# A change to a kernel

A Trainium2 kernel in raw Bass. Each change is traced through the code before it is run; then its result is given, and at the end why.

## The inputs

From the reference program:

~~~python
D_MODEL = 1024
BATCH = 1
SEQ = 128
DEPTH = 1
DEC_BATCH = 1
DEC_SEQ = 128
PAST_LEN = 128
GRID_W = 64
N_HEADS = 8
HEAD_K = D_MODEL // N_HEADS
HEAD_V = D_MODEL // N_HEADS
HGRN_K = N_HEADS * HEAD_K
HGRN_V = N_HEADS * HEAD_V
CHUNK = 16
CONV_DIM = D_MODEL // 2
CONV_WIDTH = 31
N_EXPERTS = 64
N_GROUPS = 8
TOPK_GROUPS = 4
TOP_K = 8
EXPERT_FF = 256
SHARED_FF = 256
ROUTED_SCALE = 2.5
N_MOD = 6
EPS = 1e-6
IN_COLS = 3 * HGRN_K + 2 * HGRN_V + 2 * CONV_DIM + 2 * D_MODEL
kernel_name = 'hybrid_hgrn2_conformer_moe_prefix_diffusion'
_drawn_inputs = setup_inputs
def setup_inputs(seed: int = 0) -> dict:
    key = jax.random.key(seed)
    ks = jax.random.split(key, 32)
    def nrm(k, shape, scale):
        return jax.random.normal(k, shape, jnp.float32) * scale
    d = D_MODEL
    return {
        'x_prompt': nrm(ks[0], (BATCH, SEQ, d), 1.0),
        'x_sample': nrm(ks[1], (DEC_BATCH, DEC_SEQ, d), 1.0),
        'state_hgrn': nrm(ks[2], (DEC_BATCH, DEPTH, 2, N_HEADS, HEAD_K, HEAD_V), 0.3),
        'c': nrm(ks[3], (DEC_BATCH, d), 1.0),
        'c_ctx': nrm(ks[4], (d,), 1.0),
        'w_ada': nrm(ks[5], (DEPTH, d, N_MOD * d), 0.5 * d ** -0.5),
        'b_ada': nrm(ks[6], (DEPTH, N_MOD * d), 0.02),
        'norm1_g': 1.0 + nrm(ks[7], (DEPTH, d), 0.02),
        'w_in': nrm(ks[8], (DEPTH, d, IN_COLS), d ** -0.5),
        'hgrn_lb_logits': nrm(ks[9], (DEPTH, 2, HGRN_K), 0.5),
        'hgrn_norm_g': 1.0 + nrm(ks[10], (DEPTH, HGRN_V), 0.02),
        'w_proj_hgrn': nrm(ks[11], (DEPTH, HGRN_V, d), HGRN_V ** -0.5),
        'conv_dw_w': nrm(ks[12], (DEPTH, CONV_WIDTH, CONV_DIM), CONV_WIDTH ** -0.5),
        'conv_dw_b': nrm(ks[13], (DEPTH, CONV_DIM), 0.02),
        'conv_norm_g': 1.0 + nrm(ks[14], (DEPTH, CONV_DIM), 0.02),
        'conv_norm_b': nrm(ks[15], (DEPTH, CONV_DIM), 0.02),
        'w_proj_conv': nrm(ks[16], (DEPTH, CONV_DIM, d), CONV_DIM ** -0.5),
        'w_out': nrm(ks[17], (DEPTH, d, d), d ** -0.5),
        'norm2_g': 1.0 + nrm(ks[18], (DEPTH, d), 0.02),
        'w_router': nrm(ks[19], (DEPTH, d, N_EXPERTS), d ** -0.5),
        'router_bias': nrm(ks[20], (DEPTH, N_EXPERTS), 0.01),
        'w_expert_gate_up': nrm(ks[21], (DEPTH, N_EXPERTS, d, 2 * EXPERT_FF), d ** -0.5),
        'w_expert_down': nrm(ks[22], (DEPTH, N_EXPERTS, EXPERT_FF, d), EXPERT_FF ** -0.5),
        'w_shared_gate_up': nrm(ks[23], (DEPTH, d, 2 * SHARED_FF), d ** -0.5),
        'w_shared_down': nrm(ks[24], (DEPTH, SHARED_FF, d), SHARED_FF ** -0.5),
        'final_norm_g': 1.0 + nrm(ks[25], (d,), 0.02),
    }
def setup_inputs(seed=0):
    import zlib
    import numpy as np
    out = dict(_drawn_inputs(seed))
    spreads = {}
    factors = {'state_hgrn': 8.0,
     'norm1_g': 2.875,
     'hgrn_norm_g': 6.231,
     'conv_dw_b': 19.177,
     'conv_norm_g': 29.614,
     'conv_norm_b': 37.912,
     'final_norm_g': 7.965,
     'norm2_g': 4.464,
     'router_bias': 3.184}
    for name, (base, spread) in spreads.items():
        noise = np.random.default_rng([zlib.crc32(name.encode()), seed]).standard_normal(out[name].shape)
        drawn = base * np.exp(spread * noise) if base else spread * noise
        out[name] = jnp.asarray(drawn.astype(out[name].dtype))
    for name, factor in factors.items():
        out[name] = (out[name] * factor).astype(out[name].dtype)
    return out
~~~

## The kernel

This version passes the check below. Parts that the changes do not touch are left out, as marked.

~~~python
from contextlib import ExitStack
import concourse.bass as bass
from concourse import mybir
from concourse.alu_op_type import AluOpType as ALU
ACT = mybir.ActivationFunctionType
F32 = mybir.dt.float32
F32R = mybir.dt.float32r
I32 = mybir.dt.int32
U32 = mybir.dt.uint32
AX = mybir.AxisListType.X
P = 128
D = 1024
KD = D // P
NS = 2
T = NS * P
H = 8
NE = 64
# ... lines 18 to 20 left out
EPS = 1e-6
# ... lines 22 to 27 left out
FIXED, WIDE, MIDDLE, NARROW = 6, 3, 25, 30
FIRST_FIXED = NE - FIXED
RANKED = NE - FIXED
# ... lines 31 to 40 left out
NR = RANKED + NX
# ... lines 42 to 50 left out
for n_step, n_items in enumerate(ITEMS_OF):
# ... lines 52 to 56 left out
    for n_part in range(3):
# ... lines 58 to 64 stand in the diff
assert len(RANK_OF) == RANKED and len(CHUNK_NO) == 3 * NE + 3 and len(PLACES) == NCHUNK
# ... lines 66 to 70 left out
C_ECOL = C_LT + 64
C_SUM = C_ECOL + 1
C_KEY = C_SUM + NS
C_KEYCOL = C_KEY + NE
C_ALL = C_KEYCOL + 1
# ... lines 76 to 81 left out
M_SH1, M_SC1, M_GT1, M_SH2, M_SC2, M_GT2 = 0, 8, 16, 24, 32, 40
# ... lines 83 to 86 left out
        self.eng, self.sem, self.n = eng, sem, 0
# ... lines 88 to 93 left out
    def step(self, instruction):
        self.mark(instruction)
        self.wait()
def build(nc, A, outs):
    y_prompt, y_sample, new_state = outs
    ctx = ExitStack()
    with ctx:
        def at(name, kb, shape, dt=F32):
            return nc.alloc_sbuf_tensor_at(name, shape, dt, offset=BASE + int(kb * KB))
        def sem(name):
            return ctx.enter_context(nc.semaphore(name))
# ... lines 105 to 109 left out
        x_t = at("x_t", 96, [P, KD, T])
        h_t = at("h_t", 104, [P, KD, T])
        qk = at("qk", 112, [P, 4, 16 * P])
        xn = at("xn", 128, [P, NS, D])
# ... lines 114 to 122 left out
        s0 = at("s0", 168, [P, 16, P])
# ... lines 124 to 132 stand in the diff
        tmp = at("tmp", 185, [P, 2, 512])
        consts = at("consts", 189, [P, C_ALL])
        vec = at("vec", 194.5, [P, P])
        small = at("small", 195, [P, 256])
        ones = at("ones", 196, [P, P])
# ... lines 138 to 149 left out
        shift_row = at("shift_row", 128, [P, NS, D])
# ... lines 151 to 166 left out
        e_row = at("e_row", 196.5, [P, NR + 4], I32)
# ... lines 168 to 171 left out
        inv2 = at("inv2", 180, [P, T])
# ... lines 173 to 179 stand in the diff
        rt = at("rt", 197, [P, 2048])
        def pb(name):
            return ctx.enter_context(nc.psum_tensor(name, [P, 512], F32))
        bank = [pb(f"bank{i}") for i in range(8)]
# ... lines 184 to 188 left out
        gain2 = sm(32, 16)
# ... lines 190 to 199 left out
        ms2 = sm(152, 2)
# ... lines 201 to 203 left out
        u1_bias = sm(168, 8)
        ssqf = sm(156, 2)
# ... lines 206 to 213 stand in the diff
        own_dve, own_act = sem("own_dve"), sem("own_act")
        vec_ready, vec_copied = sem("vec_ready"), sem("vec_copied")
        ssq_ready, rms_ready = sem("ssq_ready"), sem("rms_ready")
        s_pad, part_ready, part_copied = sem("pad_zeroed"), sem("ada_partial"), sem("ada_partial_copied")
        c_sig, c_silu = sem("c_sig"), sem("c_silu")
        xn_done = sem("xn_done")
        mod_ready, mod_done = sem("mod_ready"), sem("mod_done")
        proj_ready = sem("proj_ready")
        act_evac, dve_evac = sem("act_evac"), sem("dve_evac")
        h1_hi_done, h1_lo_done = sem("h1_hi_done"), sem("h1_lo_done")
        w_hi_done, w_lo_done, w_used = sem("w_hi_done"), sem("w_lo_done"), sem("w_even_parts_used")
# ... lines 225 to 231 left out
        o_ready, o_copied, osq_ready = sem("o_ready"), sem("o_copied"), sem("o_ssq_ready")
        oms_done, orms_done = sem("o_ms_done"), sem("o_rms_done")
        odiag_done, ob_ready, ob_used = sem("o_diag_done"), sem("o_bcast_ready"), sem("o_normed")
# ... lines 235 to 244 stand in the diff
        lg_ready, lg_sig, lg_mask = sem("logits_ready"), sem("scores_done"), sem("mask_done")
        shared_done = sem("shared_down_done")
        s_x1_kept, s_x1_back = sem("x1_stored"), sem("x1_loaded")
        sq_summed, x1_ready, x1_copied = sem("x1_squares_summed"), sem("x1_by_token_ready"), sem("x1_by_token_copied")
        g2_ready, g2_evac = sem("gate2_ready"), sem("gate2_evac")
        s_g2_kept, s_g2_back = sem("gate2_stored"), sem("gate2_loaded")
        cnt_ready, nx_done, end_ready, oh_done = map(sem, ("count_ready", "nx_done", "end_ready", "onehot_done"))
        pt1_ready, pt1_copied = sem("post_ready"), sem("post_copied")
        hot_done, order_ready, order_done = sem("ranked_onehot_done"), sem("expert_order_ready"), sem("expert_order_done")
        weights_done = sem("fixed_weights_done")
        items_ready, items_done = sem("items_ready"), sem("items_done")
        built, ga_ready, ga_evac, gbk_ready, gbk_evac = map(sem, ("built", "gather_a", "gather_a_evac", "gather_b", "gather_b_evac"))
# ... lines 257 to 267 left out
        for half in range(2):
# ... lines 269 to 277 left out
        split = ["u2", "q0", "zf0", "zb0", "q1", "zf1", "zb1"]
        apart = len(split)
        split += ["v0", "v1", "og0", "og1", "ga0", "ga1", "gb0", "gb1", "ph0", "ph1", "wo0", "wo1"]
        number = {name: n for n, (name, _) in enumerate(blocks)}
# ... lines 282 to 288 left out
        in_place = [[name for name, _ in blocks if place[name] == i] for i in range(4)]
# ... lines 290 to 300 stand in the diff
        def tile_of(name):
            src = blocks[number[name]][1]
            k, n = src.shape[1], src.shape[2]
            return ring[place[name]][:, 0:k * n].rearrange("p (k c) -> p k c", k=k)
# ... lines 305 to 334 left out
        def fill_bank(name, j=0):
            return bank[fill_no[name, j] % 4]
        def released(eng, name):
            if name in split[:apart]:
                eng.wait_ge(w_lo_done, 4 * split.index(name) + 4)
# ... lines 340 to 346 stand in the diff
        def evacuated(eng, name, j=0):
            eng.wait_ge(fills[fill_no[name, j]][2], fills[fill_no[name, j]][3])
        def filled(eng, name, j=0):
            eng.wait_ge(proj_ready, fill_no[name, j] + 1)
# ... lines 351 to 377 left out
        mask = r(NS * NE).rearrange("p (s e) -> p s e", s=NS)
# ... lines 379 to 381 left out
        posm = r(NS * NE).rearrange("p (s e) -> p s e", s=NS)
# ... lines 383 to 395 left out
        first_gather_bank = (bank[4], bank[6], bank[7], bank[0])
# ... lines 397 to 409 left out
        loads_small = [(by_row(A["c_ctx"]), rows[R_C:R_C + 8, :]), (by_row(A["c"][0]), rows[R_C + 8:R_C + 16, :]),
                       (by_row(A["b_ada"][0]), rows[R_BADA:R_BADA + 48, :]), (by_row(A["norm1_g"][0]), rows[R_G1:R_G1 + 8, :]),
                       (by_row(A["norm2_g"][0]), rows[R_G2:R_G2 + 8, :]), (by_row(A["hgrn_norm_g"][0]), rows[R_HG:R_HG + 8, :]),
                       (A["hgrn_lb_logits"][0].rearrange("a (k p) -> (a k) p", p=P), rows[R_LB:R_LB + 16, :]),
                       (by_row(A["conv_dw_b"][0]), rows[R_DWB:R_DWB + 4, :]), (by_row(A["conv_norm_g"][0]), rows[R_CNG:R_CNG + 4, :]),
                       (by_row(A["conv_norm_b"][0]), rows[R_CNB:R_CNB + 4, :]),
# ... lines 416 to 418 left out
        def _(sp):
            def load_block(name):
                before = in_place[place[name]].index(name) - 1
# ... lines 422 to 433 stand in the diff
            sp.dma_start(s0[:, :, :], A["state_hgrn"][0, 0].rearrange("a h k v -> k (a h) v")).then_inc(s_s0, 16)
            released(sp, "pc")
            sp.dma_start(w_r[:, :, :], A["w_router"][0].rearrange("(k p) e -> p k e", p=P)).then_inc(s_wr, 16)
# ... lines 437 to 449 left out
            def mod_row(m, s):
                return A["mod_rows"].rearrange("(k s) (m c) -> s m k c", s=NS, m=2)[s:s + 1, m].broadcast_to([P, KD, P])
            for number in range(NCHUNK):
                if number == 3:
# ... lines 454 to 460 stand in the diff
                    load_block("wo1")
                    released(sp, "ph1")
# ... lines 463 to 473 stand in the diff
# ... lines 474 to 537 left out
        def _(pool):
# ... lines 539 to 544 stand in the diff
# ... lines 545 to 568 left out
            for j in (1, 2):
                pool.wait_ge(x1_sq, j + 1)
                first = tmp[:, 0, :] if j == 1 else sq_sum[:, :]
# ... lines 572 to 578 stand in the diff
                rsqrt(rmsf[:, s:s + 1], ssqf[:, s:s + 1], 1).then_inc(f_rms, 1)
# ... lines 580 to 589 stand in the diff
                act.wait_ge(part_ready, j + 1)
# ... lines 591 to 600 stand in the diff
                                     ACT.Copy).then_inc(act_evac, 1)
# ... lines 602 to 612 left out
            def split_hi(n, quarters):
                loaded(act, split[n])
                for q in quarters:
                    if n not in (0, apart + 1):
                        if split[n - 1][0] == "v" and q < 2:
                            act.wait_ge(w_used, used_by[n - 1] + 1)
                        elif split[n - 1][0] == "v":
                            filled(act, split[n - 1], 1)
                        elif q % 2:
                            filled(act, split[n - 1], q // 2)
                        else:
                            act.wait_ge(w_used, used_by[n - 1] + 1 + q // 2)
                    nc.scalar.activation(part_hi(n, q), tile_of(split[n])[:, :, q * P:(q + 1) * P], ACT.Copy).then_inc(w_hi_done, 1)
# ... lines 626 to 634 left out
            act.wait_ge(mod_done, 4)
            for k in range(KD):
# ... lines 637 to 643 stand in the diff
            act.wait_ge(mod_ready, ada_after["u1"] + 1)
# ... lines 645 to 766 left out
            act.wait_ge(b_ready, 2)
            nc.scalar.activation(b_row[:, :], bank[6][:, 0:NS * NE], ACT.Copy).then_inc(b_copied, 1)
            act.wait_ge(ob_ready, 4)
# ... lines 770 to 779 stand in the diff
            act.wait_ge(inv_rms2_done, 1)
            for s in range(NS):
                nc.scalar.activation(diag_inv[:, s * P:(s + 1) * P], ident, ACT.Copy, scale=inv_rms2[:, s:s + 1]).then_inc(diag_inv_done, 1)
# ... lines 783 to 788 left out
            def gathered(part, n, src=bank[0]):
                act.wait_ge(ga_ready, n)
                nc.scalar.activation(xg[:, 2 * part:2 * part + 2, :].rearrange("p k n -> p (k n)"), src[:, :], ACT.Copy).then_inc(ga_evac, 1)
# ... lines 792 to 831 left out
        def _(dve):
# ... lines 833 to 851 left out
            def modulation(j0, j1, ready, n):
                dve.wait_ge(mod_ready, ready)
                for s in range(NS):
                    last = V.tensor_tensor(mod_v[:, j0:j1, s], bank[7][:, 256 + 2 * j0:256 + 2 * j1].rearrange("p (j s) -> p j s", s=NS)[:, :, s],
                                           vec[:, R_BADA + j0:R_BADA + j1], ALU.add)
                    last.then_inc(mod_done, 1)
                dve.wait_ge(mod_done, n)
            def gains(dst, scale, gain):
# ... lines 860 to 865 stand in the diff
                                       ALU.add, ALU.mult).then_inc(gain1_done, 1)
            dve.wait_ge(gain1_done, 2)
            for j in (0, 2):
                filled(dve, f"h{j}")
                for kk in range(2):
                    for s in range(NS):
                        k = 2 * j + kk
                        src = fill_bank(f"h{j}")[:, kk * T + s * P:kk * T + (s + 1) * P]
# ... lines 874 to 879 stand in the diff
                for s in range(NS):
# ... lines 881 to 895 stand in the diff
# ... lines 896 to 946 left out
            def og_gate(half):
                for j in range(2):
                    n = half * 2 + j
                    dve.wait_ge(og_sig, n + 1)
                    for hh in range(2):
                        hd = half * 4 + j * 2 + hh
# ... lines 953 to 959 stand in the diff
                n_split = split.index("og0") + level
# ... lines 961 to 1040 left out
            for j in range(4):
# ... lines 1042 to 1050 left out
                    merged_lo(j)
# ... lines 1052 to 1074 stand in the diff
            dve.wait_ge(s_g2_kept, 16)
            own.mark(V.memset(selm, -BIG))
            own.mark(V.memset(neg, -1.0))
            own.mark(V.memset(pos_i[:, :, NR:NR + 4], -1.0))
# ... lines 1079 to 1087 stand in the diff
            for s in range(NS):
# ... lines 1089 to 1091 left out
            def one_hot(out, pos, width, items):
                iota = consts_x[:, X_IOTA + 1:X_IOTA + 1 + width].unsqueeze(1).broadcast_to([P, items, width])
                return V.tensor_tensor(out.rearrange("t (e j) -> t e j", e=items), iota, pos.unsqueeze(2).broadcast_to([P, items, width]), ALU.is_equal)
# ... lines 1095 to 1115 stand in the diff
                V.tensor_copy(comb_p[:, :, :], comb_i[:, :, bass.ds(j, 4)]).then_inc(built, 1)
# ... lines 1117 to 1145 left out
            V.tensor_tensor(mask, rep, selm, ALU.not_equal).then_inc(lg_mask, 1)
            filled(dve, "hr", 1)
# ... lines 1148 to 1154 stand in the diff
                filled(dve, "hr", j // 2 * 2 + 1)
                h_rest(j)
# ... lines 1157 to 1177 stand in the diff
            own.step(V.tensor_tensor(size[0:NE, 1:2], size[0:NE, 1:2], size[0:NE, 2:3], ALU.add))
# ... lines 1179 to 1300 left out
        def _(pe):
# ... lines 1302 to 1313 left out
            def to_channels(name, src, j):
                b = open_fill(*name)
                for kk in range(2):
                    for s in range(NS):
                        k = 2 * j + kk
                        ins = nc.tensor.transpose(b[:, kk * T + s * P:kk * T + (s + 1) * P], src[:, s, k * P:(k + 1) * P], ident)
                return ins
            def ada_partial(j):
                arrived(f"ada{ADA[j]}")
                if j >= 2:
                    pe.wait_ge(part_copied, j - 1)
                w = tile_of(f"ada{ADA[j]}")
                for k in range(KD):
                    g = k % 4
                    ins = mm(bank[4 + j % 2][32 * g:32 * g + 32, :], c_pad[:, k, :], w[:, k, :], start=(k < 4), stop=(k >= 4))
                ins.then_inc(part_ready, 1)
# ... lines 1330 to 1338 left out
            pe.wait_ge(s_x, 32)
            for j in range(4):
# ... lines 1341 to 1350 stand in the diff
                for j in range(n):
# ... lines 1352 to 1362 left out
            def project_parts(name, q):
                n = split.index(name)
                b = open_fill(name, q // 2) if q % 2 == 0 else fill_bank(name, q // 2)
# ... lines 1366 to 1371 stand in the diff
                pe.wait_ge(h1_lo_done, KD)
# ... lines 1373 to 1375 left out
            def project_split(name, x_hi, x_lo, hi_done, lo_done, late=False, after=None):
                n = split.index(name)
# ... lines 1378 to 1383 stand in the diff
                            pe.wait_ge(hi_done, 3 + ks[0] // 6)
# ... lines 1385 to 1424 left out
            def ada_within_u1(q, k):
                if (q, k) == (2, 0):
                    ada_partial(2)
                if (q, k) == (3, 0):
                    ada_sum(2)
                    ada_partial(3)
# ... lines 1431 to 1445 stand in the diff
                quarter(name, 0)
# ... lines 1447 to 1465 left out
                if level == 1:
                    pe.wait_ge(csq_done, 1)
                    sq = upad[:, :, :, :].rearrange("p c s u -> p (c s u)")
                    for s in range(NS):
                        for c in range(CC):
# ... lines 1471 to 1477 stand in the diff
                    pe.wait_ge(cdiag_done, 2)
                    mm(bank[6][:, 0:T], ones[:, :], tmp[:, 0, 0:T], start=True, stop=True).then_inc(cb_ready, 1)
# ... lines 1480 to 1497 left out
# ... lines 1498 to 1504 stand in the diff
# ... lines 1505 to 1552 left out
            pe.wait_ge(b_copied, 1)
            for s in range(NS):
# ... lines 1555 to 1568 stand in the diff
# ... lines 1569 to 1577 left out
            def two_routers(q):
                if q == 0:
# ... lines 1580 to 1598 stand in the diff
# ... lines 1599 to 1630 left out
            def scatter(b, s, h, first=False, last=False):
                for part in (y_hi, y_lo):
                    ins = mm(y_acc[s][h][:, :], sel_t[b][:, s * P:(s + 1) * P], part[h][:, :], start=(first and part is y_hi), stop=(last and part is y_lo))
# ... lines 1634 to 1642 stand in the diff
                ins = mm(bank[5][0:NE, 192:192 + NE], ones[:, 0:NE], mask[:, s, :], start=(s == 0), stop=(s == 1))
            ins.then_inc(cnt_ready, 1)
            def first_gather(n, s, src):
                for part in range(4):
                    for c in range(2):
                        ins = mm(first_gather_bank[part][:, c * 2 * P:(c + 1) * 2 * P], src[:, s, 2 * part + c, :], sel_p[:, s, :], start=(n == 0 and c == 0), stop=(n == 3 and c == 1))
                    if n == 3:
                        ins.then_inc(gbk_ready if part % 2 else ga_ready, 1)
            pe.wait_ge(built, 1)
# ... lines 1652 to 1657 stand in the diff
# ... lines 1658 to 1682 left out
            def shared_down():
# ... lines 1684 to 1687 left out
                for s in range(NS):
                    for hf in range(2):
                        for c in range(2):
# ... lines 1691 to 1697 stand in the diff
# ... lines 1698 to 1835 left out
    key = np.where(n[:NE] < FIRST_FIXED, NE - 1 - n[:NE], -P * P * 4 - n[:NE])
# ... lines 1837 to 1845 left out
def kernel(**inputs):
# ... lines 1847 to 1851 left out
    for name in INPUTS:
        array = np.ascontiguousarray(inputs[name])
        arrays[f"in_{name}"] = array
        aps[name] = nc.dram_tensor(f"in_{name}", array.shape, mybir.dt.from_np(array.dtype), kind="ExternalInput").ap()
    arrays["in_consts"] = constants()
    aps["consts"] = nc.dram_tensor("in_consts", (P, C_ALL), F32, kind="ExternalInput").ap()
    arrays["in_consts_x"] = routing_constants()
    aps["consts_x"] = nc.dram_tensor("in_consts_x", (P, X_ALL), F32, kind="ExternalInput").ap()
    aps["mod_rows"] = nc.dram_tensor("mod_rows_kept", (NS * KD, 2 * P), F32, kind="Internal").ap()
# ... lines 1861 to 1866 left out
~~~

## The check

Each version is built for the chip and then run in the instruction-level simulator with its race detector on. The run must end, and the outputs must be finite and agree with the reference within bounds. A version can fail by a data race, a semaphore race, a deadlock, NaN or inf, wrong values, a read of memory that it has not written, or a refusal by the build. The simulator fills memory that was never written with NaN and refuses most reads of bytes that still belong to an earlier tile.

## Change 1, to the kernel above

~~~diff
--- before.py
+++ after.py
@@ -58,7 +58,7 @@
         for n_item in range(n_items):
             CHUNK_NO[n_step, n_part, n_item] = len(CHUNK_NO)
 CHUNK_AT = {number: key for key, number in CHUNK_NO.items()}
-PLACES = [152, 160, 168, 112, 120, 88, 16, 24, 80, 144, 32, 40, 0, 8, 72, 48, 56, 96]
+PLACES = [152, 160, 168, 112, 120, 88, 16, 24, 80, 144, 32, 40, 48, 0, 8, 72, 56, 96]
 EXTRA_PLACES = 12
 FINAL_PLACES = (15, 16, 17)
 LOADS_BEFORE_EXTRAS = (len(CHUNK_NO) - EXTRA_PLACES) // NCHUNK + 1
@@ -124,9 +124,11 @@
         h1_hi = at("h1_hi", 168, [P, KD, T], F32R)
         h1_lo = at("h1_lo", 104, [P, KD, T], F32R)
         x_gained = at("x_gained", 152, [P, KD, T])
+        shift_pad = at("shift_pad", 200, [P, KD, 32])
+        u1_part = at("u1_part", 128, [P, 512])
         w_hi = at("w_hi", 64, [P, 4, KD, P], F32R)
         w_lo = at("w_lo", 80, [P, 4, KD, P], F32R)
-        ring_hi = at("ring_hi", 48, [P, KD, 4 * P], F32R)
+        ring_hi = at("ring_hi", 48, [P, 4, KD, P], F32R)
         ring_lo = [at(f"ring_lo{i}", 16 * i, [P, KD, 4 * P], F32R) for i in range(3)]
         upad = at("upad", 176, [P, CC, NS, UW])
         conv = at("conv", 181, [P, CC, T])
@@ -173,7 +175,7 @@
         fin = at("fin", 64, [P, NS, D])
         fin_sq = at("fin_sq", 112, [P, NS, D])
         g2row = at("g2row", 96, [P, NS, D])
-        fin_g = at("fin_g", 48, [P, D])
+        fin_g = at("fin_g", 72, [P, D])
         x1_back = at("x1_back", 56, [P, KD, T])
         x1 = at("x1", 104, [P, NS, D])
         sq_sum = at("sq_sum", 178, [P, 512])
@@ -206,8 +208,8 @@
         rmsf = sm(158, 2)
         nwork = small[0:1, 162:163].bitcast(I32)
         mod_v = mod[:, :, :]
-        s_x, s_cst, s_rows, s_s0, s_wr = map(sem, ("x_and_final_gain_loaded", "consts_loaded", "rows_loaded", "s0_loaded", "masks_router_and_routing_consts_loaded"))
-        gain1_done, u1_bias_ready = sem("gain1_done"), sem("u1_bias_ready")
+        s_x, s_cst, s_rows, s_s0, s_wr = map(sem, ("x_and_final_gain_loaded", "consts_loaded", "rows_loaded", "s0_then_shift_rows_loaded", "masks_router_and_routing_consts_loaded"))
+        gain1_done, u1_bias_ready, u1_part_ready = map(sem, ("gain1_done", "u1_bias_ready", "u1_bias_rows_made_then_copied"))
         s_w = [sem(f"ring_loaded{i}") for i in range(4)]
         s_chunk = [sem(f"chunk_loaded{i}") for i in range(NCHUNK)]
         s_init = sem("init_done")
@@ -235,10 +237,10 @@
         o_hi_done, o_lo_done, m_hi_done, m_lo_done = map(sem, ("o_hi_done", "o_lo_done", "merged_hi_done", "merged_lo_done"))
         s_state = sem("state_stored")
         merged = sem("merged")
-        x1_sq, ssq2_ready, ms2_done, rms2_done = sem("x1_squared"), sem("ssq2_ready"), sem("ms2_done"), sem("rms2_done")
+        x1_half, x1_sq, ssq2_ready, ms2_done, rms2_done = sem("x1_channel_block_6_done"), sem("x1_squared"), sem("ssq2_ready"), sem("ms2_done"), sem("rms2_done")
         diag2_done, spread2, inv2_done = sem("diag2_done"), sem("rms2_spread"), sem("inv2_done")
         h2_done, g_done = sem("h2_done"), sem("x1_times_gain_done")
-        s_shift, b_ready, b_copied = map(sem, ("shift_rows_loaded", "router_shift_ready", "router_shift_copied"))
+        b_ready, b_copied = map(sem, ("router_shift_ready", "router_shift_copied"))
         lg_done, inv_rms2_done, diag_inv_done = sem("logits_done"), sem("inverse_rms_done"), sem("inverse_rms_diag_done")
         h_hi_done = sem("h2_hi_done")
         sg_ready, sg_done, su_ready, act_s_done = map(sem, ("shared_gate_ready", "shared_silu_done", "shared_up_ready", "shared_act_done"))
@@ -290,11 +292,12 @@
         def loaded(eng, name):
             eng.wait_ge(s_w[place[name]], 16 * (in_place[place[name]].index(name) + 1))
         def part_hi(n, q):
-            return w_hi[:, q, :, :] if n <= apart else ring_hi[:, :, q * P:(q + 1) * P]
+            return w_hi[:, q, :, :] if n <= apart else ring_hi[:, q, :, :]
         def part_lo(n, q):
             return w_lo[:, q, :, :] if n < apart else ring_lo[place[split[n]]][:, :, q * P:(q + 1) * P]
         def column_half_hi(n, half):
-            return w_hi[:, 2 * half:2 * half + 2, :, :].rearrange("p q k c -> p k q c") if n <= apart else ring_hi[:, :, half * 2 * P:(half + 1) * 2 * P]
+            hi = w_hi if n <= apart else ring_hi
+            return hi[:, 2 * half:2 * half + 2, :, :].rearrange("p q k c -> p k q c")
         def column_half_lo(n, half):
             return ring_lo[place[split[n]]][:, :, half * 2 * P:(half + 1) * 2 * P]
         used_by = [sum(1 if name[0] == "v" else 2 for name in split[:n]) for n in range(len(split))]
@@ -340,7 +343,7 @@
             elif name[:3] == "ada":
                 eng.wait_ge(part_ready, ADA.index(int(name[3:])) + 1)
             elif name == "u1":
-                eng.wait_ge(u1_bias_ready, 1)
+                eng.wait_ge(u1_part_ready, 1)
             else:
                 last = {"pc": ("pc", 3)}.get(name, (name, 1))
                 eng.wait_ge(proj_ready, fill_no[last] + 1)
@@ -422,12 +425,14 @@
                 if before >= 0:
                     released(sp, in_place[place[name]][before])
                 sp.dma_start(tile_of(name), dict(blocks)[name]).then_inc(s_w[place[name]], 16)
+            for x, dst in loads_small[0::2]:
+                sp.dma_start(dst, x).then_inc(s_rows, 16)
             load_block("ada2")
             for s, x in enumerate((A["x_prompt"], A["x_sample"])):
                 sp.dma_start(x_tok[:, s, :], x[0]).then_inc(s_x, 16)
             for name, _ in blocks[1:-2]:
                 load_block(name)
-                if name == "ada1":
+                if name == "u2":
                     sp.dma_start(consts[:, C_MASK:C_TRI], A["consts"][:, C_MASK:C_TRI]).then_inc(s_wr, 16)
                     sp.dma_start(b_router[:, :], A["router_bias"].broadcast_to([P, NE])).then_inc(s_wr, 16)
             filled(sp, "gb1", 1)
@@ -454,7 +459,7 @@
                     sp.wait_ge(o_ready, 4)
                     sp.wait_ge(s_g2_kept, 16)
                     for s in range(NS):
-                        sp.dma_start(shift_row[:, s, :].rearrange("p (k c) -> p k c", k=KD), mod_row(0, s)).then_inc(s_shift, 16)
+                        sp.dma_start(shift_row[:, s, :].rearrange("p (k c) -> p k c", k=KD), mod_row(0, s)).then_inc(s_s0, 16)
                 if number == 5:
                     sp.wait_ge(ob_used, 4)
                 if number == 6:
@@ -463,11 +468,13 @@
                 if number == 10:
                     released(sp, "wo0")
                 if number == 12:
+                    filled(sp, "wo1", 0)
+                if number == 13:
                     released(sp, "wo1")
                 if number == 17:
                     sp.wait_ge(s_x1_kept, 16)
-                    sp.wait_ge(x1_sq, 4)
-                    sp.wait_ge(g_done, 4)
+                    sp.wait_ge(x1_sq, 5)
+                    sp.wait_ge(g_done, 5)
                 load_fixed(number)
             def freed(number):
                 if CHUNK_AT[number][0] == "shared gate and up":
@@ -539,6 +546,7 @@
             def rsqrt(out, in_, n):
                 return nc.gpsimd.tensor_tensor(out, in_, mhalf[:, 0:n], ALU.pow)
             nc.gpsimd.memset(c_pad[:, :, :], 0.0).then_inc(s_pad, 1)
+            nc.gpsimd.memset(shift_pad[:, :, :], 0.0).then_inc(s_pad, 1)
             nc.gpsimd.memset(mhalf, -0.5).then_inc(s_init, 1)
             nc.gpsimd.memset(ones[:, :], 1.0).then_inc(s_init, 1)
             nc.gpsimd.memset(upad[:, :, :, :], 0.0).then_inc(s_init, 1)
@@ -572,7 +580,7 @@
                 if j > 1:
                     pool.wait_ge(sq_summed, j - 1)
                 nc.gpsimd.tensor_tensor(sq_sum[:, :], first, tmp[:, j % 2, :], ALU.add).then_inc(sq_summed, 1)
-            pool.wait_ge(ms2_done, 2)
+            pool.wait_ge(ms2_done, 1)
             rsqrt(rms2, ms2, 2).then_inc(rms2_done, 1)
             for s in range(NS):
                 pool.wait_ge(f_ssq, s + 1)
@@ -580,10 +588,10 @@
         @block.scalar
         def _(act):
             own = Own(act, own_act)
-            for x, dst in loads_small:
-                act.dma_start(dst, x).then_inc(s_rows, 16)
             for c in (slice(C_ID, C_MASK), slice(C_TRI, C_ALL)):
                 act.dma_start(consts[:, c], A["consts"][:, c]).then_inc(s_cst, 16)
+            for x, dst in loads_small[1::2]:
+                act.dma_start(dst, x).then_inc(s_rows, 16)
             act.wait_ge(vec_copied, 1)
             nc.scalar.activation(csig, vec[:, R_C:R_C + 16], ACT.Sigmoid).then_inc(c_sig, 1)
             def copy_partial(j):
@@ -591,10 +599,10 @@
                 if j >= 2:
                     act.wait_ge(mod_ready, j - 1)
                 nc.scalar.activation(tmp[:, j % 2, :], bank[4 + j % 2][:, :], ACT.Copy).then_inc(part_copied, 1)
+            copy_partial(0)
             act.wait_ge(s_x, 32)
             for s in range(NS):
                 own.mark(nc.scalar.activation(xn[:, s, :], x_tok[:, s, :], ACT.Square, accum_out=ssq[:, s:s + 1]))
-            copy_partial(0)
             for j in range(4):
                 filled(act, f"xt{j}")
                 nc.scalar.activation(x_t[:, 2 * j:2 * j + 2, :].rearrange("p k t -> p (k t)"), fill_bank(f"xt{j}")[:, :],
@@ -637,7 +645,11 @@
                 for s in range(NS):
                     ins = nc.scalar.activation(h1_hi[:, k, s * P:(s + 1) * P], x_gained[:, k, s * P:(s + 1) * P], ACT.Identity, bias=mod_v[:, M_SH1 + k, s:s + 1])
                 ins.then_inc(h1_hi_done, 1)
-            split_hi(0, (0, 1))
+                if k == 3:
+                    split_hi(0, (0,))
+            split_hi(0, (1,))
+            act.wait_ge(u1_part_ready, 1)
+            nc.scalar.activation(u1_part[:, :], bank[6][:, :], ACT.Copy).then_inc(u1_part_ready, 1)
             evacuate_u1(1)
             split_hi(0, (2, 3))
             copy_partial(ada_after["u1"])
@@ -770,10 +782,15 @@
             for j in range(4):
                 if j < 2:
                     split_hi(split.index("wo1"), (2 * j, 2 * j + 1))
-                evacuated(act, f"wo{j // 2}", j % 2)
-                if j >= 2:
-                    act.wait_ge(sq_summed, 1)
-                nc.scalar.activation(tmp[:, j % 2, :], x_t[:, 2 * j:2 * j + 2, :].rearrange("p k t -> p (k t)"), ACT.Square).then_inc(x1_sq, 1)
+                if j < 3:
+                    evacuated(act, f"wo{j // 2}", j % 2)
+                    if j == 2:
+                        act.wait_ge(sq_summed, 1)
+                    nc.scalar.activation(tmp[:, j % 2, :], x_t[:, 2 * j:2 * j + 2, :].rearrange("p k t -> p (k t)"), ACT.Square).then_inc(x1_sq, 1)
+            act.wait_ge(x1_half, 1)
+            nc.scalar.activation(tmp[:, 1, 0:T], x_t[:, 6, :], ACT.Square).then_inc(x1_sq, 1)
+            evacuated(act, "wo1", 1)
+            nc.scalar.activation(tmp[:, 1, T:2 * T], x_t[:, 7, :], ACT.Square).then_inc(x1_sq, 1)
             act.dma_start(A["x1"], x_t[:, :, :].rearrange("p k t -> p (k t)")).then_inc(s_x1_kept, 16)
             act.wait_ge(lg_done, 1)
             nc.scalar.activation(score.rearrange("p s e -> p (s e)"), logits, ACT.Sigmoid).then_inc(lg_sig, 1)
@@ -860,6 +877,10 @@
                 g = dst.rearrange("p (k s) -> p k s", s=NS)
                 for s in range(NS):
                     own.step(V.scalar_tensor_tensor(g[:, :, s], mod_v[:, scale:scale + 8, s], 1.0, vec[:, gain:gain + 8], ALU.add, ALU.mult))
+            def split_lo(n, quarters):
+                for q in quarters:
+                    dve.wait_ge(w_hi_done, 4 * n + q + 1)
+                    V.tensor_tensor(part_lo(n, q), tile_of(split[n])[:, :, q * P:(q + 1) * P], part_hi(n, q).bitcast(F32), ALU.subtract).then_inc(w_lo_done, 1)
             modulation(8, 16, 2, 2)
             for s in range(NS):
                 V.scalar_tensor_tensor(gain1.rearrange("p (k s) -> p k s", s=NS)[:, :, s], mod_v[:, M_SC1:M_SC1 + 8, s], 1.0, vec[:, R_G1:R_G1 + 8],
@@ -874,6 +895,8 @@
                         ins = V.tensor_scalar(x_gained[:, k, s * P:(s + 1) * P], src, gain1[:, 2 * k + s:2 * k + s + 1], None, ALU.mult)
                 ins.then_inc(dve_evac, 1)
             modulation(0, 8, 4, 4)
+            dve.wait_ge(s_pad, 2)
+            V.tensor_copy(shift_pad[:, :, 0:NS], mod_v[:, M_SH1:M_SH1 + KD, :]).then_inc(mod_done, 1)
             evacuated(dve, "h3")
             for k in range(KD):
                 dve.wait_ge(h1_hi_done, k + 1)
@@ -881,15 +904,14 @@
                     c = slice(s * P, (s + 1) * P)
                     ins = V.scalar_tensor_tensor(h1_lo[:, k, c], x_gained[:, k, c], mod_v[:, M_SH1 + k, s:s + 1], h1_hi[:, k, c].bitcast(F32), ALU.add, ALU.subtract)
                 ins.then_inc(h1_lo_done, 1)
-            def split_lo(n, quarters):
-                for q in quarters:
-                    dve.wait_ge(w_hi_done, 4 * n + q + 1)
-                    V.tensor_tensor(part_lo(n, q), tile_of(split[n])[:, :, q * P:(q + 1) * P], part_hi(n, q).bitcast(F32), ALU.subtract).then_inc(w_lo_done, 1)
-            split_lo(0, range(4))
-            dve.wait_ge(u1_bias_ready, 1)
-            own.step(V.tensor_copy(u1_bias, bank[6][:, 0:8]))
+                if k == 3:
+                    split_lo(0, (0,))
+            split_lo(0, range(1, 4))
             for j in range(2):
                 split_lo(1, (2 * j, 2 * j + 1))
+                if j == 0:
+                    dve.wait_ge(u1_bias_ready, 1)
+                    own.step(V.tensor_copy(u1_bias, bank[6][:, 0:8]))
                 evacuated(dve, "u2", j)
                 sg = tmp[:, j, :].rearrange("p (c s t) -> p c s t", c=2, s=NS)
                 for c in range(2):
@@ -953,7 +975,7 @@
                         ins = V.scalar_tensor_tensor(og[:, hd, :], fill_bank(f"og{half}", j)[:, hh * T:(hh + 1) * T], vec[:, R_HG + hd:R_HG + hd + 1],
                                                      tmp[:, n % 2, hh * T:(hh + 1) * T], ALU.mult, ALU.mult)
                     ins.then_inc(dve_evac, 1)
-            modulation(16, 48, 12, 6)
+            modulation(16, 48, 12, 7)
             gains(gain2, M_SC2, R_G2)
             for level in range(LEVELS):
                 m = 1 << level
@@ -1052,23 +1074,37 @@
                 else:
                     merged_lo(j)
                     split_lo(next_split, (3,))
+            def gained(k):
+                for s in range(NS):
+                    ins = V.tensor_scalar(h_t[:, k, s * P:(s + 1) * P], x_t[:, k, s * P:(s + 1) * P], gain2[:, 2 * k + s:2 * k + s + 1], None, ALU.mult)
+                if k % 2 or k == 6:
+                    ins.then_inc(g_done, 1)
             for j in range(4):
                 key = (f"wo{j // 2}", j % 2)
                 if j < 2:
                     split_lo(split.index("wo1"), (2 * j,))
-                filled(dve, *key)
                 for kk in range(2):
+                    if j < 3:
+                        if kk == 0:
+                            filled(dve, *key)
+                    elif kk == 0:
+                        dve.wait_ge(w_used, used_by[split.index("wo1")] + 2)
+                    else:
+                        filled(dve, *key)
                     for s in range(NS):
                         k = 2 * j + kk
                         dst = x_t[:, k, s * P:(s + 1) * P]
-                        ins = V.scalar_tensor_tensor(dst, fill_bank(*key)[:, kk * T + s * P:kk * T + (s + 1) * P], mod_v[:, M_GT1 + k, s:s + 1], dst, ALU.mult, ALU.add)
+                        src = bank[4][:, s * P:(s + 1) * P] if k == KD - 1 else fill_bank(*key)[:, kk * T + s * P:kk * T + (s + 1) * P]
+                        ins = V.scalar_tensor_tensor(dst, src, mod_v[:, M_GT1 + k, s:s + 1], dst, ALU.mult, ALU.add)
+                    if j == 3 and kk == 0:
+                        ins.then_inc(x1_half, 1)
+                        dve.wait_ge(x1_half, 1)
+                        gained(6)
                 ins.then_inc(dve_evac, 1)
                 evacuated(dve, *key)
-                for kk in range(2):
-                    for s in range(NS):
-                        k = 2 * j + kk
-                        ins = V.tensor_scalar(h_t[:, k, s * P:(s + 1) * P], x_t[:, k, s * P:(s + 1) * P], gain2[:, 2 * k + s:2 * k + s + 1], None, ALU.mult)
-                ins.then_inc(g_done, 1)
+                if j < 3:
+                    gained(2 * j)
+                gained(2 * j + 1)
                 if j < 2:
                     split_lo(split.index("wo1"), (2 * j + 1,))
             dve.wait_ge(s_state, 16)
@@ -1079,9 +1115,8 @@
             own.mark(V.memset(comb_i[:, :, NR:NR + 4], 0.0))
             own.mark(V.memset(e_row[:, :], 0))
             own.mark(V.memset(hotb[0:NE, 0:RANKED], 0.0))
-            dve.wait_ge(ssq2_ready, 2)
-            for s in range(NS):
-                V.tensor_scalar(ms2[:, s:s + 1], bank[4 + s][:, 0:1], 1.0 / D, EPS, ALU.mult, ALU.add).then_inc(ms2_done, 1)
+            dve.wait_ge(ssq2_ready, 3)
+            V.tensor_scalar(ms2, bank[5][:, 0:NS], 1.0 / D, EPS, ALU.mult, ALU.add).then_inc(ms2_done, 1)
             dve.wait_ge(rms2_done, 1)
             dve.wait_ge(lg_ready, 1)
             dve.wait_ge(b_copied, 2)
@@ -1095,21 +1130,22 @@
             def one_hots(i):
                 widths = STEPS[2 * i] + STEPS[2 * i + 1]
                 items, static = len(widths), max(0, min(4, FIXED - 4 * i))
-                at_ = 0
-                for j in range(items):
-                    if j + 1 < items and widths[j + 1] == widths[j] and j + 1 != static:
-                        continue
-                    first = min(m for m in range(j + 1) if set(widths[m:j + 1]) == {widths[j]} and not m < static <= j)
-                    n = j + 1 - first
-                    for s in range(NS):
+                for s in range(NS):
+                    at_ = 0
+                    for j in range(items):
+                        if j + 1 < items and widths[j + 1] == widths[j] and j + 1 != static:
+                            continue
+                        first = min(m for m in range(j + 1) if set(widths[m:j + 1]) == {widths[j]} and not m < static <= j)
+                        n = j + 1 - first
                         if j < static:
                             pos = posm[:, s, FIRST_FIXED + 4 * i + first:FIRST_FIXED + 4 * i + first + n]
                         else:
                             j0 = sum(ITEMS_OF[:2 * i]) + first - FIXED
                             pos = pos_i[:, s, j0:j0 + n]
                         ins = one_hot(sel_p[:, s, at_:at_ + n * widths[j]], pos, widths[j], n)
-                    at_ += n * widths[j]
-                ins.then_inc(built, 1)
+                        at_ += n * widths[j]
+                    if i == 0 or s == NS - 1:
+                        ins.then_inc(built, 1)
             def extra_one_hots(j):
                 for s in range(NS):
                     one_hot(sel_p[:, s, :], pos_i[:, s, bass.ds(j, 4)], CX, 4)
@@ -1148,7 +1184,7 @@
             h_rest(0)
             dve.wait_ge(lg_mask, 1)
             dve.wait_ge(cnt_ready, 1)
-            own.step(V.scalar_tensor_tensor(posm, bank[5][:, 0:NS * NE].rearrange("p (s e) -> p s e", s=NS), 1.0, mask, ALU.add, ALU.mult))
+            own.step(V.scalar_tensor_tensor(posm, bank[4][:, 0:NS * NE].rearrange("p (s e) -> p s e", s=NS), 1.0, mask, ALU.add, ALU.mult))
             dve.wait_ge(s_wr, 64)
             one_hots(0)
             for j in (1, 2, 3):
@@ -1157,21 +1193,22 @@
             def gathered(part, n, src=bank[1]):
                 dve.wait_ge(gbk_ready, n)
                 V.tensor_copy(xg[:, 2 * part:2 * part + 2, :].rearrange("p k n -> p (k n)"), src[:, :]).then_inc(gbk_evac, 1)
+            dve.wait_ge(cnt_ready, 2)
             own.mark(V.scalar_tensor_tensor(key_row[0:NE, :], bank[5][0:NE, 192:192 + NE], 64.0, consts[0:NE, C_KEY:C_KEY + NE], ALU.mult, ALU.add))
             own.step(V.scalar_tensor_tensor(key_col[0:NE, :], bank[5][0:NE, 128:129], 64.0, consts[0:NE, C_KEYCOL:C_KEYCOL + 1], ALU.mult, ALU.add))
             own.step(V.tensor_scalar(above[0:NE, :], key_row[0:NE, :], key_col[0:NE, 0:1], None, ALU.is_gt))
             own.step(V.tensor_reduce(rank_e[0:NE, :], above[0:NE, :], AX, ALU.add))
             V.tensor_scalar(hot[0:NE, 0:RANKED], consts_x[0:NE, X_RANK:X_RANK + RANKED], rank_e[0:NE, 0:1], None, ALU.is_equal).then_inc(hot_done, 1)
+            gathered(1, 1, first_gather_bank[1])
+            dve.wait_ge(order_ready, 1)
+            V.tensor_copy(e_row[0:1, 0:RANKED], bank[5][0:1, 320:320 + RANKED]).then_inc(order_done, 1)
+            gathered(3, 2, first_gather_bank[3])
             own.step(V.tensor_tensor(comb, score, mask, ALU.mult))
             own.step(V.tensor_reduce(wsum, comb, AX, ALU.add))
             own.step(V.reciprocal(wrec, wsum))
             for s in range(NS):
                 ins = V.tensor_scalar(comb[:, s, :], comb[:, s, :], wrec[:, s:s + 1], ROUTED_SCALE, ALU.mult, ALU.mult)
             ins.then_inc(weights_done, 1)
-            gathered(1, 1, first_gather_bank[1])
-            dve.wait_ge(order_ready, 1)
-            V.tensor_copy(e_row[0:1, 0:RANKED], bank[5][0:1, 320:320 + RANKED]).then_inc(order_done, 1)
-            gathered(3, 2, first_gather_bank[3])
             own.mark(V.tensor_scalar(size[0:NE, 0:1], rank_e[0:NE, :], float(WIDE), 64.0, ALU.is_lt, ALU.mult))
             own.mark(V.tensor_scalar(size[0:NE, 1:2], rank_e[0:NE, :], float(RANKED), 32.0, ALU.is_ge, ALU.mult))
             own.step(V.tensor_scalar(size[0:NE, 2:3], rank_e[0:NE, :], float(WIDE + MIDDLE), -32.0, ALU.is_ge, ALU.mult))
@@ -1341,10 +1378,12 @@
                 to_channels((f"xt{j}", 0), x_tok, j).then_inc(proj_ready, 1)
             ada_sum(0)
             pe.wait_ge(xn_done, 2)
-            for j in range(4):
+            ada_partial(1)
+            for j in range(2):
                 to_channels((f"h{j}", 0), xn, j).then_inc(proj_ready, 1)
-            ada_partial(1)
             ada_sum(1)
+            for j in range(2, 4):
+                to_channels((f"h{j}", 0), xn, j).then_inc(proj_ready, 1)
             def project(name, rhs, kk=KD, n=2, before_k=None, after_k=None):
                 arrived(name)
                 w = tile_of(name)
@@ -1366,6 +1405,8 @@
                 out = b[:, (q % 2) * T:(q % 2 + 1) * T]
                 pe.wait_ge(w_lo_done, 4 * n + q + 1)
                 for k in range(KD):
+                    if (n, q) == (0, 0):
+                        pe.wait_ge(h1_hi_done, k + 1)
                     mm(out, part_hi(n, q)[:, k, :], h1_hi[:, k, :], start=(k == 0), stop=False)
                 for k in range(KD):
                     mm(out, part_lo(n, q)[:, k, :], h1_hi[:, k, :], start=False, stop=False)
@@ -1378,6 +1419,8 @@
                 for q in range(4):
                     b = open_fill(name, q // 2) if q % 2 == 0 else fill_bank(name, q // 2)
                     out = b[:, (q % 2) * T:(q % 2 + 1) * T]
+                    if (name, q) == ("wo1", 3):
+                        out = bank[4][:, 0:T]
                     pe.wait_ge(w_lo_done, 4 * n + q + 1)
                     for ks in (range(0, 6), range(6, 8)):
                         if late and q == 0:
@@ -1431,15 +1474,20 @@
                 if (q, k) == (3, 4):
                     ada_sum(3)
             project("u1", x_gained, before_k=lambda k: evacuated(pe, f"h{k // 2}"), after_k=ada_within_u1)
-            pe.wait_ge(mod_done, 4)
-            for c in range(4):
-                for k in range(KD):
-                    ins = mm(bank[6][:, 2 * c:2 * c + 2], tile_of("u1")[:, k, c * P:(c + 1) * P], mod_v[:, M_SH1 + k, :], start=(k == 0), stop=(k == KD - 1))
-            ins.then_inc(u1_bias_ready, 1)
+            pe.wait_ge(mod_done, 5)
+            for k in range(KD):
+                g = k % 4
+                ins = mm(bank[6][32 * g:32 * g + 32, :], shift_pad[:, k, :], tile_of("u1")[:, k, :], start=(k < 4), stop=(k >= 4))
+            ins.then_inc(u1_part_ready, 1)
             ada_partial(4)
             for name in ("u2", "q0", "zf0", "zb0", "q1", "zf1", "zb1"):
                 for q in range(4):
                     project_parts(name, q)
+                if name == "u2":
+                    pe.wait_ge(u1_part_ready, 2)
+                    for c in range(4):
+                        ins = mm(bank[6][:, 2 * c:2 * c + 2], u1_part[:, c * P:(c + 1) * P], consts[:, C_SUM:C_SUM + NS], start=True, stop=True)
+                    ins.then_inc(u1_bias_ready, 1)
                 ada_sum(ada_after[name] - 1)
                 ada_partial(ada_after[name])
             for level, name in zip(range(-1, LEVELS), ("v0", "v1", "og0", "og1", "ga0", "ga1", "gb0", "gb1")):
@@ -1471,7 +1519,7 @@
                             ins = mm(bank[6][:, 256 + s:257 + s], sq[:, c * T + s * P:c * T + (s + 1) * P], ones[:, 0:1], start=(c == 0), stop=(c == CC - 1))
                     ins.then_inc(cvar_ready, 1)
                 if level == 3:
-                    pe.wait_ge(mod_done, 6)
+                    pe.wait_ge(mod_done, 7)
                     nc.tensor.transpose(bank[7][0:NS * KD, 0:P], mod_v[:, M_SH2:M_SH2 + KD, :].rearrange("p k s -> p (k s)"), ident)
                     nc.tensor.transpose(bank[7][0:NS * KD, P:2 * P], mod_v[:, M_GT2:M_GT2 + KD, :].rearrange("p k s -> p (k s)"), ident).then_inc(g2_ready, 1)
                 if level == 4:
@@ -1498,7 +1546,7 @@
             def squares(g):
                 pe.wait_ge(o_copied, g + 1)
                 if g == 0:
-                    pe.wait_ge(mod_done, 6)
+                    pe.wait_ge(mod_done, 7)
                 else:
                     pe.wait_ge(oms_done, g)
                 for i in range(4):
@@ -1555,14 +1603,13 @@
                 ins = mm(bank[6][:, s * NE:(s + 1) * NE], b_col[:, s:s + 1].broadcast_to([NE, P]), consts[0:NE, C_ID:C_ID + NE], start=True, stop=True)
             ins.then_inc(b_ready, 1)
             project_split("wo0", m_hi, m_lo, m_hi_done, m_lo_done, late=True)
-            def sum_squares(part, first, last):
-                for s in range(NS):
-                    for c in range(2):
-                        ins = mm(bank[4 + s][:, 0:1], part[:, c * T + s * P:c * T + (s + 1) * P], ones[:, 0:1], start=(first and c == 0), stop=(last and c == 1))
+            def sum_squares(part, blocks_of, first, last):
+                for c in blocks_of:
+                    for s in range(NS):
+                        ins = mm(bank[5][:, s:s + 1], part[:, c * T + s * P:c * T + (s + 1) * P], ones[:, 0:1], start=(first and (c, s) == (0, 0)), stop=(last and (c, s) == (1, 1)))
                 ins.then_inc(ssq2_ready, 1)
             def router(k):
-                if k % 2 == 0:
-                    pe.wait_ge(g_done, k // 2 + 1)
+                pe.wait_ge(g_done, k // 2 + 1 if k < KD - 1 else 5)
                 for s in range(NS):
                     ins = mm(bank[6 + s][:, 0:NE], h_t[:, k, s * P:(s + 1) * P], w_r[:, k, :], start=(k == 0), stop=(k == KD - 1))
                 return ins
@@ -1580,19 +1627,22 @@
                     pe.wait_ge(b_copied, 2)
                 router(2 * q)
                 router(2 * q + 1)
+                if q == 2:
+                    pe.wait_ge(sq_summed, 2)
+                    pe.wait_ge(o_copied, 4)
+                    sum_squares(sq_sum, range(2), True, False)
             project_split("wo1", m_hi, m_lo, m_hi_done, m_lo_done, after=two_routers)
+            router(6)
+            pe.wait_ge(x1_sq, 4)
+            sum_squares(tmp[:, 1, :], (0,), False, False)
             gained_to_tokens(0)
+            pe.wait_ge(x1_sq, 5)
+            sum_squares(tmp[:, 1, :], (1,), False, True)
+            router(7).then_inc(lg_ready, 1)
             gained_to_tokens(2)
-            pe.wait_ge(sq_summed, 2)
-            pe.wait_ge(o_copied, 4)
-            sum_squares(sq_sum, True, False)
-            pe.wait_ge(x1_sq, 4)
-            sum_squares(tmp[:, 1, :], False, True)
-            router(6)
-            router(7).then_inc(lg_ready, 1)
             gained_to_tokens(1)
             gained_to_tokens(3)
-            pe.wait_ge(s_shift, 32)
+            pe.wait_ge(s_s0, 48)
             for j in range(4):
                 add_shift(j)
             def shared_up(n):
@@ -1634,9 +1684,9 @@
                 return ins
             tri = consts[:, C_TRI:C_TRI + P]
             pe.wait_ge(lg_mask, 1)
-            mm(bank[5][:, 0:NE], tri, mask[:, 0, :], start=True, stop=True)
-            mm(bank[5][:, NE:2 * NE], tri, mask[:, 1, :], start=True, stop=False)
-            mm(bank[5][:, NE:2 * NE], ones[:, :], mask[:, 0, :], start=False, stop=True)
+            mm(bank[4][:, 0:NE], tri, mask[:, 0, :], start=True, stop=True)
+            mm(bank[4][:, NE:2 * NE], tri, mask[:, 1, :], start=True, stop=False)
+            mm(bank[4][:, NE:2 * NE], ones[:, :], mask[:, 0, :], start=False, stop=True).then_inc(cnt_ready, 1)
             for s in range(NS):
                 mm(bank[5][0:NE, 128:129], mask[:, s, :], ones[:, 0:1], start=(s == 0), stop=(s == 1))
             for s in range(NS):
@@ -1652,6 +1702,7 @@
             pe.wait_ge(lg_done, 1)
             pe.wait_ge(h_hi_done, 2)
             first_gather(0, 0, h_hi)
+            pe.wait_ge(built, 2)
             pe.wait_ge(h_hi_done, 4)
             first_gather(1, 1, h_hi)
             evacuated(pe, "hr", 1)
@@ -1691,7 +1742,7 @@
                             ins = mm(y_acc[s][hf][:, :], act_s[:, c, s * P:(s + 1) * P], w_sd[:, c, hf * 512:(hf + 1) * 512], start=False, stop=False)
                 ins.then_inc(shared_done, 1)
             def gather_next(i, weights):
-                pe.wait_ge(built, i + 2)
+                pe.wait_ge(built, i + 3)
                 pe.wait_ge(pt_evac, i * 2 + 2)
                 if isinstance(i, int) and i == SHARED_STEP // 2:
                     pe.wait_ge(sg_done, 1)
~~~

### Trace

**Step 1. Hunks in order.**
- `PLACES`: indices 12 to 15 become 48, 0, 8, 72.
- New `shift_pad` (200, 1 KiB) and `u1_part` (128, 2 KiB); `ring_hi` becomes quarter-major; `fin_g` moves 48 to 72.
- `u1_part_ready` and `x1_half` are new; `s_shift` is folded into `s_s0`.
- `part_hi` and `column_half_hi` follow the layout; `released("u1")` waits `u1_part_ready`.
- SP: half of the small loads, masks after `u2`, shift rows on `s_s0`, gates at chunks 12, 13 and 17.
- Pool: `shift_pad` memset, `ms2_done` 1.
- ACT: `copy_partial(0)` earlier, `split_hi(0)` in pieces, `u1_part` copy, last square in halves.
- DVE: `shift_pad` copy on `mod_done`, early `split_lo`, later `u1_bias`, `gained`, single `ms2`, `one_hots` by `s`, counts in bank 4, gathers before weights.
- PE: `ada_partial(1)` and `ada_sum(1)` moved, per-k waits, row-form u1 bias in bank 6, `wo1` quarter 3 in bank 4, `sum_squares` in bank 5, `cnt_ready` twice, `built` plus one.

**Step 2. Chunk places.** `ring_hi` quarter q is KD*P*4 = 4 KiB, so quarters 0 and 1 cover 48 to 56. Chunk 12 goes to 48 after `filled(sp, "wo1", 0)`. That fill closes after quarters 0 and 1, which PE multiplied after `w_lo_done`, hence after DVE read the same hi parts. Quarters 2 and 3 lie in 56 to 64, which chunk 16 takes behind `released(sp, "wo1")`. Chunks 13 and 14 at 0 and 8 sit behind the same wait. `FINAL_PLACES` 15, 16, 17 are now 72, 56, 96, matching `fin_g`, `x1_back`, `g2row`; `fin` is 64 to 72 and touches none of them.

**Step 3. `column_half_hi`.** For ring parts it now yields [P, KD, 2, P] instead of [P, KD, 256]. Is that legal for the users? `v0` has n = 7 = `apart` and already took the `w_hi` branch with the same rearrange, beside a flat `column_half_lo`. Every ring user gets a shape with the same element order.

**Step 4. `mod_done`.** `modulation(8,16)` gives 2, `modulation(0,8)` gives 4, the pad copy 5, `modulation(16,48)` 7. The shown waits are for 2, 4, 5 or 7, with ACT's 4 still before the copy. The pad copy waits `s_pad` 2, the second Pool memset, so the zeros precede columns 0:NS.

**Step 5. u1 bias.** Eight matmuls put [32, 512] into bank 6 rows 32g; k = 0..3 start and k = 4..7 accumulate, one quadrant each. The Trainium skill's PSUM page makes zero regions per bank and quadrant, so one quadrant's start spares the others. K is 128, M 32, N 512: one bank.

ACT waits 1, copies to `u1_part`, and makes the count 2; PE waits 2 before rewriting bank 6 columns 0 to 8. The second increment cannot precede the first, so SP's wait for 1 means the PE one. The sum uses `C_SUM`, NS columns, giving channel by s, the layout of the old `2*c:2*c+2`. The row pattern of `C_SUM` is left out; its filling for `ada_sum` is the only evident purpose.

**Step 6. Does `u1_part` collide?** It overlays `xn` (128 to 136) and `qk` (32 KiB from 112). PE's transposes of `xn` all precede the u1 bias on its queue, and ACT copies after that. `qk` is filled from q0 onward, and q0 comes after the bias sum on PE. `shift_pad` at 200 lies in `rt` (197 to 205), whose shown contents are routing values, made long after PE's u1 work. Early tenants of 200 are in left-out lines.

**Step 7. Early split.** At k = 3 ACT makes `w_hi_done` 1, and DVE makes `w_lo_done` 1. PE may then start u2 quarter 0 before all of `h1_hi` exists; `pe.wait_ge(h1_hi_done, k + 1)` covers each k, and `h1_lo_done, KD` stands before the low product.

A cycle? ACT waits `u1_part_ready` 1 before quarters 2 and 3, but PE posts it before u2. PE waits for 2 after u2, and ACT posted that before those quarters. DVE waits `u1_bias_ready` after `split_lo(1, (0, 1))`; of the split weights PE needs only u2's parts to get there. No circle.

**Step 8. h transposes.** `ada_sum(1)` now stands before h2 and h3. The DVE gain needs `mod_ready` 2, that sum, and DVE empties h0 and h2 afterwards. h2 and h3 hold no condition for the sum. `copy_partial(1)` is unseen, but it had to precede anything needing the gain.

**Step 9. Small loads and `s_s0`.** The halves `[0::2]` and `[1::2]` cover every row, still 16 each. Shift rows raise `s_s0` to 48, and PE waits 48, the full sum. Could a wait of 16 for `s0` be met by them? They are issued after `o_ready` 4, when outputs using the state exist.

**Step 10. `wo1` tail.** DVE waits `w_used` at `used_by + 2`, the count `split_hi` uses for quarter 2. It reads columns 0:256 of the fill bank while PE writes quarter 3 to bank 4, so the banks differ. Block 7 is read from bank 4 after `filled`, offset `s*P`, matching `out = bank[4][:, 0:T]`. The placement of the `w_used` increment is left out.

`x1_half` goes 0 to 1 once, and DVE waits on it before `gained(6)`. `g_done` counts k = 1, 3, 5, 6, 7 as 1 to 5; `router` waits 1,1,2,2,3,3,4,5. `x1_sq` is 3 after the loop, then 4 and 5; Pool waits 2 and 3, PE 4 and 5, SP 5. `tmp[:, 1]` is rewritten after ACT's `sq_summed` 1, so Pool has read it.

**Step 11. `sum_squares`.** Both s columns share bank 5. Only (c, s) = (0, 0) of the first call starts; column 1 then finds clear bits and overwrites, an idiom the PSUM page allows. Calls increment `ssq2_ready` to 3, as DVE waits. PE's wait for `sq_summed` 2 in hook q = 2 needs DVE's j = 2, which needs only fill (`wo1`, 0): finished. `ms2` [P, 2] from `bank[5][:, 0:NS]` fits, and Pool waits 1.

**Step 12. Order of `gained_to_tokens`.** `(0)` follows `router(6)`, g_done 4; `(2)`, `(1)` and `(3)` follow `router(7)`, g_done 5. The old order already ran `(0)` and `(2)` before the g_done 4 wait, so they take early blocks or wait themselves.

**Step 13. Counts and one-hots.** Bank 4 is written after `lg_mask`, which DVE posts after its block 7 read. DVE makes `posm` from bank 4 at `cnt_ready` 1 while PE writes bank 5; bank 5 is read at 2. First gather reuses bank 4 behind `built` 1, after `posm`. `built` is 1 for s = 0, 2 for s = 1, then i + 2 after `one_hots(i)`; `gather_next(i)` waits i + 3 for i + 1. `at_` resets per s, so columns agree.

**Step 14. Weights after gathers.** DVE now posts `weights_done` after waiting `gbk_ready` and `order_ready`. A circle would need PE to await `weights_done` first. The shown PE lines up to `first_gather(1, 1, h_hi)` hold no such wait; the rest is left out, so no failure is shown.

**Step 15. Weighing.** No printed line yields a fault. The riskiest access is DVE's read of the open `wo1` fill, closed by the `w_used` wait and `out = bank[4][:, 0:T]`. Remaining doubt lies in unseen waits on `weights_done`, `mod_done` and bank 4. The version is expected to pass.

Verdict before the run: it passes the check (chance of passing: 77 in 100).

### Result

The version passed the check. It also gave the right result on a Trainium2 chip.

## Why change 1 passed

A near version failed with a data race:

~~~text
RaceCondition: Single-core race (core 0)
READ(h1_hi_71) without proper synchronization with prior op WRITE(h1_hi_71) which is Activation instruction #38, but this READ is only synchronized with Activation instructions through #37.
Prior Instruction I-2147 : ACT Activation out=[dt.float32r@h1_hi_71_set+1024:[[2048, 128], [1, 128]]] in=[dt.float32@x_gained_73_set+1024:[[2048, 128], [1, 128]], dt.float32@mod_99_set+8:[[96, 128], [1, 1]], 1, 0] func=ActivationFunctionType.Identity 
[cut]
~~~

From that version to this one:

~~~diff
--- before.py
+++ after.py
@@ -1406,4 +1406,6 @@
                 pe.wait_ge(w_lo_done, 4 * n + q + 1)
                 for k in range(KD):
+                    if (n, q) == (0, 0):
+                        pe.wait_ge(h1_hi_done, k + 1)
                     mm(out, part_hi(n, q)[:, k, :], h1_hi[:, k, :], start=(k == 0), stop=False)
                 for k in range(KD):
~~~

The place that the near version breaks is the first product of `u2`. In the kernel before the change `split_hi(0, (0, 1))` came after all `h1_hi` writes on ACT. PE's `pe.wait_ge(w_lo_done, 4 * n + q + 1)` therefore reached back, through DVE's `w_hi_done` wait, past every block of `h1_hi`. The change moves quarter 0 forward: `if k == 3: split_hi(0, (0,))`. That chain then covers only k = 0 to 3, while PE reads all eight blocks.

`if (n, q) == (0, 0): pe.wait_ge(h1_hi_done, k + 1)` replaces the lost order block by block. ACT increments `h1_hi_done` once per k, after s = 1. Later quarters follow on PE's queue.

The near version lacks those two lines. Its message names the ACT write at `h1_hi_71_set+1024`. A block is 256 elements, so this is k = 4, s = 0; the bias offset `mod_99_set+8` agrees (4 * 2). The read was synchronized only through Activation #37, likely the quarter 0 split, and #38 is the next write. The cut message does not show the reader; the two added lines stand only before this matmul, PE's first read of block 4.

The rule is the skill's overview: engines run in parallel and synchronize only through semaphores. The message applies it. The full version passed in the simulator and gave the right result on a chip; the near version on a chip is not run.

The trace in hindsight. Step 7 decided it: it saw that PE may start `u2` quarter 0 before all of `h1_hi` exists, and closed that with `pe.wait_ge(h1_hi_done, k + 1)`, the lines the near version lacks. Step 15 ranked the open `wo1` fill as riskier; the near run tests only the `h1_hi` place.

Steps 5 (the `C_SUM` pattern), 6 (early tenants at 200), 8 (`copy_partial(1)`), 10 (where `w_used` is incremented), 12 (`gained_to_tokens`) and 14 (later waits on `weights_done`) rested on left-out lines or inference. The pass settles these doubts for this version as run.

To carry over. When a step is moved forward on one engine and another engine's wait hangs on it, list which earlier writes that wait used to cover, and check that each one now behind the moved step is covered by another wait before the read.
